# A change to a kernel

A Trainium2 kernel in raw Bass. Each change is traced through the code before it is run; then its result is given, and at the end why.

## The inputs

From the reference program:

~~~python
D_MODEL = 1024
BATCH = 1
SEQ = 512
DEPTH = 2
DEC_BATCH = 8
DEC_SEQ = 4
PAST_LEN = 256
PAGE_SIZE = 128
PLE_DIM = 256
GLA_HEADS = 4
GLA_DK = 64
GLA_DV = 128
GLA_RANK = 16
GLA_GATE_NORM = 16.0
MLSTM_HEADS = 4
MLSTM_DQK = 64
MLSTM_DV = 128
MLSTM_FGATE_BIAS = 3.0
DIFF_HEADS = 4
DIFF_DQK = 64
DIFF_DV = 2 * DIFF_DQK
ROT_DIM = DIFF_DQK // 4
ROPE_THETA = 500000.0
Q_BLOCK = 128
CHUNK = 64
D_FF = -(-8 * D_MODEL // (3 * 256)) * 256
EPS = 1e-6
N_BRANCH = 3
GLA_VW = GLA_HEADS * GLA_DV
MLSTM_VW = MLSTM_HEADS * MLSTM_DV
DIFF_VW = DIFF_HEADS * DIFF_DV
MIX_V = GLA_VW + MLSTM_VW + DIFF_VW
IN_SPLITS = (GLA_HEADS * GLA_DK, GLA_HEADS * GLA_DK, GLA_VW, GLA_VW, GLA_RANK,
             MLSTM_HEADS * MLSTM_DQK, MLSTM_HEADS * MLSTM_DQK, MLSTM_VW, MLSTM_VW, 2 * MLSTM_HEADS,
             2 * DIFF_HEADS * DIFF_DQK, 2 * DIFF_HEADS * DIFF_DQK, DIFF_VW)
D_IN = sum(IN_SPLITS)
kernel_name = 'hybrid_gla_mlstm_diffattn_decode_step'
~~~

The reference program's inputs, by name, type and shape:

~~~text
x_prompt: float32 [1, 512, 1024]
x_sample: float32 [8, 4, 1024]
cache_k: float32 [2, 20, 128, 8, 64]
cache_v: float32 [2, 20, 128, 4, 128]
state_gla: float32 [2, 8, 4, 64, 128]
state_mlstm_c: float32 [2, 8, 4, 64, 128]
state_mlstm_n: float32 [2, 8, 4, 64]
state_mlstm_m: float32 [2, 8, 4]
page_table: int32 [8, 2]
p_prompt: float32 [2, 1, 512, 256]
p_sample: float32 [2, 8, 4, 256]
g_mix: float32 [2, 1024]
w_in: float32 [2, 1024, 4632]
w_gla_gk: float32 [2, 16, 256]
b_gla_gk: float32 [2, 256]
g_gla_norm: float32 [2, 128]
b_mlstm_if: float32 [2, 8]
g_mlstm_norm: float32 [2, 128]
diff_lambda: float32 [2, 4, 64]
g_diff_norm: float32 [2, 128]
w_branch: float32 [2, 1536, 1024]
w_gate: float32 [2, 1024, 3072]
w_out: float32 [2, 1024, 1024]
g_ffn: float32 [2, 1024]
w_ffn_gate: float32 [2, 1024, 2816]
w_ffn_up: float32 [2, 1024, 2816]
w_ffn_down: float32 [2, 2816, 1024]
g_ple: float32 [2, 1024]
w_ple_gate: float32 [2, 1024, 1024]
w_ple_proj: float32 [2, 256, 1024]
g_final: float32 [1024]
~~~

## The kernel

This version passes the check below. Parts that the changes do not touch are left out, as marked.

~~~python
from contextlib import ExitStack
import concourse.bass as bass
from concourse import mybir
F32 = mybir.dt.float32
F32R = mybir.dt.float32r
I32 = mybir.dt.int32
ALU = mybir.AluOpType
ACT = mybir.ActivationFunctionType
AX = mybir.AxisListType
P = 128
D = 1024
KD = D // P
SEQ, DEC_BATCH, DEC_SEQ = 512, 8, 4
NS = DEC_BATCH * DEC_SEQ
T = SEQ + NS
HALF = T // 2
PT = SEQ // P
TILES = [P] * PT + [NS]
DEPTH = 2
PAGE, PAGES = 128, 2
HEADS, DK, DV = 4, 64, 128
# ... lines 22 to 30 left out
COL_GLA, COL_LR, COL_ML, COL_IF, COL_DF = 0, 1536, 1552, 3088, 3096
RAW, SPLIT = 4, 2
KMAX = 8
DOWN_K = [(0, 6), (6, 6), (12, 5), (17, 5)]
class Steps:
    def __init__(self, eng, sem):
        self.eng, self.sem, self.n = eng, sem, 0
    def __call__(self, ins):
        ins.then_inc(self.sem, 1)
        self.n = self.n + 1
        self.eng.wait_ge(self.sem, self.n)
class Between:
    def __init__(self, piece, total):
        self.piece, self.total, self.n = piece, total, 0
# ... lines 45 to 52 left out
        self.layer = 0
# ... lines 54 to 81 left out
def halves(ap):
    return ap.rearrange("p (h n) -> p h n", h=2)
def program(nc, a, c, o):
    ctx = ExitStack()
    with ctx:
# ... lines 87 to 94 left out
            def put(self, name, shape, dt=F32):
                n = 4
                for s in shape[1:]:
                    n *= s
                n = (n + 31) // 32 * 32
                assert self.used + n <= self.size, (name, self.used + n, self.size)
                t = nc.alloc_sbuf_tensor_at(name, shape, dt, offset=self.at + self.used)
                self.used += n
                return t
            def again(self, skip=0):
                return Area(self.at + skip, self.size - skip)
# ... lines 106 to 118 left out
        BLK = T * 4
        fixed = area(10624)
        identR = fixed.put("identR", [P, P], F32R)
        ones = fixed.put("ones", [P, P])
# ... lines 123 to 138 left out
        gains = Alternate([fixed.put(f"gains{i}", [P, 3, KD]) for i in range(2)])
# ... lines 140 to 151 left out
        rB = area(BLK).put("rB", [P, T])
# ... lines 153 to 159 left out
        a_A, a_B, a_MG = (area(8 * BLK) for _ in range(3))
# ... lines 161 to 165 left out
        xH, xL = put2("xH", xs, [P, KD, T], F32R), put2("xL", xs, [P, KD, T], F32R, KD * BLK)
# ... lines 167 to 169 left out
        tail = Area(a_VM.at, a_VM.size + a_T.size)
# ... lines 171 to 180 left out
        A = a_A.again().put("A", [P, 8, T])
# ... lines 182 to 192 left out
        sq0 = a_MG.again().put("sq0", [P, 3, T])
# ... lines 194 to 242 left out
        t = a_MG.again()
# ... lines 244 to 249 left out
        t = tail.again()
# ... lines 251 to 253 left out
        hidH, hidL = put2("hidH", hid_area, [P, KF, T], F32R), put2("hidL", hid_area, [P, KF, T], F32R, KF * BLK)
        t = tail.again(4 * BLK)
        sq2 = t.put("sq2", [P, 3, T])
        e_g = tail.again(6 * BLK).put("e_g", [P, 2, T])
# ... lines 258 to 263 stand in the diff
        G = ctx.enter_context(nc.psum_tensor("G", [P, 2, 2, 512], F32))
        M = ctx.enter_context(nc.psum_tensor("M", [P, 4, 512], F32))
        def out2(slot):
            return G[:, slot, :, 0:HALF]
        M01 = M[:, 0:2, 0:HALF]
        M23 = M[:, 2:4, 0:HALF]
        class Semaphores:
            pass
        s, sems = Semaphores(), []
        def signals(names):
            new = [ctx.enter_context(nc.semaphore(n)) for n in names.split()]
# ... lines 275 to 280 stand in the diff
        s.rreset_in, s.trig_in = signals("rreset_in trig_in")
        s.gst_in, s.mst_in, s.ptok_in = signals("gst_in mst_in ptok_in")
        s.gstore, s.mstore, s.kstore = signals("gstore mstore kstore")
        s.vstore, s.spilled, s.h_back, s.h_back2 = signals("vstore spilled h_back h_back2")
        s.w_in0, s.w_in1, s.w_in2 = signals("w_in0 w_in1 w_in2")
        s.w_in3, s.wh_split, s.wl_split = signals("w_in3 wh_split wl_split")
        s.chunk_done, s.out_taken = signals("chunk_done out_taken")
        s.xh_ready, s.xl_ready, s.sq_ready = signals("xh_ready xl_ready sq_ready")
        s.sq_used, s.stat_ps, s.r_ready = signals("sq_used stat_ps r_ready")
# ... lines 290 to 304 left out
        s.rsign_ps, s.io_in2 = signals("rsign_ps io_in2")
# ... lines 306 to 318 left out
        s.w_in = [s.w_in0, s.w_in1, s.w_in2, s.w_in3]
        s.page = [s.page0, s.page1, s.page2, s.page3]
        s.vpage = [s.vpage0, s.vpage1, s.vpage2, s.vpage3]
        def past(sem):
            return now.layer * per_layer[sem.num]
        per_layer = {x.num: PER_LAYER[x.name] for x in sems if x.name in PER_LAYER}
        CONSTS = 15
# ... lines 326 to 334 stand in the diff
            for dst, src in ((ones, "ones"), (epsc, "epsc"),
                             (gmask, "gmask"), (smask, "smask"), (sbig, "sbig"), (sneg, "sneg"), (sel, "sel"),
                             (selp, "selp"), (seqm, "seqm"), (sign, "sign")):
# ... lines 338 to 385 stand in the diff
                                   ("merge0", 12, 16), ("merge1", 12, 16), ("merge2", 12, 16), ("out", 8, 8),
                                   ("ffn", 2 * KF, 2 * KF), ("down", 4 * KD, KD), ("ple", 10, 16)):
            CHUNK[name], OUT[name] = cc, oo
            cc, oo = cc + chunks, oo + outs
        CHUNK, OUT = Numbers(CHUNK, cc), Numbers(OUT, oo)
        TOK = {"gv": 0, "kd": 5, "mv": 10, "mk": 15, "dv": 20, "dk": 25, "page": 30}
        def load_chunk(sp, n, view, src):
            if n >= RAW:
                sp.wait_ge(s.wl_split, n - (RAW - 1))
            sp.dma_start(view(raw[n % RAW]), src).then_inc(s.w_in[n % RAW], 16)
        def high_chunk(act, n, kb=KD):
            act.wait_ge(s.w_in[n % RAW], w_count(n, 0, 4))
            if n >= SPLIT:
                act.wait_ge(s.chunk_done, n - (SPLIT - 1))
            act.activation(wH[n % SPLIT][:, 0:kb, :], raw[n % RAW][:, 0:kb, :], ACT.Copy).then_inc(s.wh_split, 1)
        def low_chunk(pool, n, kb=KD):
            pool.wait_ge(s.wh_split, n + 1)
            for part in (slice(0, kb // 2), slice(kb // 2, kb)):
                turned = pool.tensor_tensor(wL[n % SPLIT][:, part, :], raw[n % RAW][:, part, :],
                                            wH[n % SPLIT][:, part, :].bitcast(F32), ALU.subtract)
            turned.then_inc(s.wl_split, 1)
        def both_loop(pool, name, count=12, per=4):
            base = CHUNK[name]
            with pool.Fori(0, count // per) as i:
                for j in range(per):
                    n = base + j
                    pool.wait_ge(s.w_in[n % RAW], w_count(n, i, per))
                    pool.wait_ge(s.chunk_done, n + per * i - (SPLIT - 1))
                    for k in (0, KD // 2):
                        half = slice(k, k + KD // 2)
# ... lines 416 to 419 left out
                    for k in (0, KD // 2):
                        half = slice(k, k + KD // 2)
                        turned = pool.tensor_tensor(wL[n % SPLIT][:, half, :], raw[n % RAW][:, half, :],
                                                    wH[n % SPLIT][:, half, :].bitcast(F32), ALU.subtract)
                    turned.then_inc(s.wl_split, 1)
# ... lines 425 to 429 left out
        def load_loop(sp, name, count, kb, source, per=4, first=0):
            base = CHUNK[name]
            def turn(i, start):
                for j in range(per):
                    n = base + j + per * i
                    if start + j >= RAW:
                        sp.wait_ge(s.wl_split, n - (RAW - 1))
                    k = kb(j)
                    sp.dma_start(raw[(base + j) % RAW][:, 0:k, :], source(i, j)).then_inc(s.w_in[(base + j) % RAW], 16)
            with sp.Fori(first, count // per) as i:
                turn(i, RAW)
        def high_loop(act, name, count, per=4):
# ... lines 442 to 444 left out
            with act.Fori(1, count // per) as i:
                for j in range(per):
                    n = base + j
                    act.wait_ge(s.w_in[n % RAW], w_count(n, i, per))
                    act.wait_ge(s.chunk_done, n + per * i - (SPLIT - 1))
                    act.activation(wH[n % SPLIT][:, :, :], raw[n % RAW][:, :, :], ACT.Copy).then_inc(s.wh_split, 1)
        def low_loop(pool, name, count, kb, per=4, first=0):
            base = CHUNK[name]
            with pool.Fori(first, count // per) as i:
                for j in range(per):
                    n = base + j
                    pool.wait_ge(s.wh_split, n + 1 + per * i)
                    pool.tensor_tensor(wL[n % SPLIT][:, 0:kb(j), :], raw[n % RAW][:, 0:kb(j), :],
                                       wH[n % SPLIT][:, 0:kb(j), :].bitcast(F32), ALU.subtract).then_inc(s.wl_split, 1)
        def blocks_product(pe, n, slot, hi, lo, blocks, start, stop):
            for at, (wk, xk) in enumerate(blocks):
                for w, x in ((wH, hi), (wH, lo), (wL, hi)):
                    for half in range(2):
                        mm = pe.matmul(G[:, slot, half, 0:HALF], w[n % SPLIT][:, wk, :],
                                       x[:, xk, half * HALF:(half + 1) * HALF],
                                       start=(start and at == 0 and w is wH and x is hi),
                                       stop=(stop and at == len(blocks) - 1 and w is wL))
            return mm
        def panel_chunk(pe, n, out, hi, lo, i=0, per=0, before=None):
            pe.wait_ge(s.wl_split, n + 1 + per * i)
            if out >= 2 or per:
                pe.wait_ge(s.out_taken, out - 1 + per * i)
            blocks = [(k, k) for k in range(KD)]
            if before is None:
                mm = blocks_product(pe, n, out % 2, hi, lo, blocks, True, True)
            else:
                for k in range(KD):
                    before(k)
                    mm = blocks_product(pe, n, out % 2, hi, lo, blocks[k:k + 1], k == 0, k == KD - 1)
            mm.then_inc(s.chunk_done, 1)
        def panel_piece(pe, name, at):
            j, part = at // 4, at % 4
            n, out = CHUNK[name] + j, OUT[name] + j
            if part == 0:
                pe.wait_ge(s.wl_split, n + 1)
                pe.wait_ge(s.out_taken, out - 1)
            mm = blocks_product(pe, n, out % 2, xH, xL, [(2 * part, 2 * part), (2 * part + 1, 2 * part + 1)],
                                part == 0, part == 3)
            if part == 3:
                mm.then_inc(s.chunk_done, 1)
        def panel_loop(pe, name, count, hi, lo, first=0, per=4):
            base, out = CHUNK[name], OUT[name]
            for j in range(first, per if first else 0):
                panel_chunk(pe, base + j, out + j, hi, lo)
            with pe.Fori(1 if first else 0, count // per) as i:
                for j in range(per):
                    panel_chunk(pe, base + j, out + j, hi, lo, i, per)
        def x_high(act, n, k, sq, gain, h_ready=None):
            if h_ready is not None:
                act.wait_ge(h_ready, past(h_ready) + k + 1)
            act.activation(xH[:, k, :], h[:, k, :], ACT.Copy, scale=gain[:, k:k + 1]).then_inc(s.xh_ready, 1)
            if k >= 3:
                act.wait_ge(s.sq_used, past(s.sq_used) + (KD - 1) * n + k - 2)
            act.activation(sq[:, k % 2 if k else 2, :], h[:, k, :], ACT.Square).then_inc(s.sq_ready, 1)
        def add_square(eng, n, k, sq):
            eng.wait_ge(s.sq_ready, past(s.sq_ready) + KD * n + k + 1)
            if k > 1:
                eng.wait_ge(s.sq_used, past(s.sq_used) + (KD - 1) * n + k - 1)
            eng.tensor_tensor(sq[:, 2, :], sq[:, 2, :], sq[:, k % 2, :], ALU.add).then_inc(s.sq_used, 1)
        def x_low(dve, n, k, gain):
            dve.wait_ge(s.xh_ready, past(s.xh_ready) + KD * n + k + 1)
            dve.scalar_tensor_tensor(out=xL[:, k, :], in0=h[:, k, :], scalar=gain[:, k:k + 1],
                                     in1=xH[:, k, :].bitcast(F32), op0=ALU.mult,
                                     op1=ALU.subtract).then_inc(s.xl_ready, 1)
        def norm_factor(act, step, n):
# ... lines 515 to 524 stand in the diff
        def to_tokens_pe(pe, first, blocks, fill=None):
            for i, n in enumerate(TILES):
                if fill is not None and i >= 2:
                    fill(1)
                if first + i >= 2:
                    pe.wait_ge(s.tok_copied, past(s.tok_copied) + first + i - 1)
                for m, src in enumerate(blocks):
                    mm = pe.transpose(M[0:n, 2 + (first + i) % 2, m * P:(m + 1) * P], src[:, i * P:i * P + n], ident[:, :])
                mm.then_inc(s.tok_ps, 1)
        def to_tokens_act(act, first, dst, cols, shape=None):
            for i, n in enumerate(TILES):
                act.wait_ge(s.tok_ps, past(s.tok_ps) + first + i + 1)
                src = M[0:n, 2 + (first + i) % 2, 0:cols]
                if shape:
                    src = src.rearrange("p (h v) -> p h v", h=shape)
                act.activation(dst(i, n), src, ACT.Copy).then_inc(s.tok_copied, 1)
# ... lines 541 to 551 left out
        def branch_squares(act, b):
            for hd in range(HEADS):
                act.activation(rO[b][:, hd, :], oraw[b][:, hd, :], ACT.Square).then_inc(s.bn_sq, 1)
        def branch_factors(act, b):
# ... lines 556 to 559 left out
            for q, pair in enumerate((slice(0, 2), slice(2, 4))):
                act.wait_ge(s.bn_ln, past(s.bn_ln) + b * HEADS + 2 * (q + 1))
                act.activation(rO[b][:, pair, :], rO[b][:, pair, :], ACT.Exp, scale=-0.5).then_inc(s.bn_r, 1)
        PAIRS = (slice(0, 2), slice(2, 4))
        def branch_high(act, b, q):
            act.wait_ge(s.bn_o, past(s.bn_o) + 2 * b + q + 1)
            act.activation(oH[b][:, PAIRS[q], :], oraw[b][:, PAIRS[q], :], ACT.Copy).then_inc(s.bn_h, 1)
# ... lines 567 to 577 left out
        def branch2_high(act, q, cols):
            act.wait_ge(s.bn_o, past(s.bn_o) + 4 + q + 1)
            act.activation(oH[2][:, ALL[q], cols], oraw[2][:, ALL[q], cols], ACT.Copy).then_inc(s.bn_h, 1)
        def branch2_scaled(dve, q, cols):
            dve.wait_ge(s.bn_r, past(s.bn_r) + 4 + q + 1)
            dve.scalar_tensor_tensor(out=oraw[2][:, ALL[q], cols], in0=oraw[2][:, ALL[q], cols], scalar=ghead[:, 2:3],
                                     in1=rO[2][:, ALL[q], cols], op0=ALU.mult, op1=ALU.mult).then_inc(s.bn_o, 1)
# ... lines 585 to 591 left out
        def branch_low(dve, step, b, q):
            dve.wait_ge(s.bn_o, past(s.bn_o) + 2 * b + q + 1)
            dve.wait_ge(s.bn_h, past(s.bn_h) + 2 * b + q + 1)
            step(dve.tensor_tensor(oL[b][:, PAIRS[q], :], oraw[b][:, PAIRS[q], :], oH[b][:, PAIRS[q], :].bitcast(F32),
                                   ALU.subtract))
            if q:
                dve.sem_inc(s.bn_l, 1)
        def take(dve, out, dst):
            dve.wait_ge(s.chunk_done, out - OUT["gla"] + CHUNK["gla"] + 1)
            dve.tensor_tensor(halves(dst), out2(out % 2), halves(rB[:, :]), ALU.mult).then_inc(s.out_taken, 1)
# ... lines 602 to 611 left out
        lo64 = [slice(0, DK), slice(DK, P)]
        def engines_of(layer):
            def at(x):
                return x[layer:layer + 1]
            last = layer == DEPTH - 1
            def layer_sp(sp):
# ... lines 618 to 630 stand in the diff
                for j in range(2):
                    sp.dma_start(bif[32 + 32 * j:32 + 32 * j + HEADS, :],
                                 at(a["b_mlstm_if"])[:, HEADS * j:HEADS * (j + 1)].rearrange("o p -> p o")).then_inc(s.par_in, 16)
                sp.dma_start(wgk[:, :], at(a["w_gla_gk"]).rearrange("o r e -> (o r) e")).then_inc(s.par_in, 16)
                sp.dma_start(lamv[:, :, :], at(a["diff_lambda"]).partition_broadcast(P).rearrange("p o r d -> p (o r) d")
                             ).then_inc(s.par_in, 16)
                sp.dma_start(lamc[:, :], at(c["lamc"]).rearrange("o p n -> (o p) n")).then_inc(s.par_in, 16)
                sp.dma_start(m_in[:, :], at(a["state_mlstm_m"]).rearrange("o b h -> h (o b)")).then_inc(s.par_in, 16)
                load_loop(sp, "gla", 12, lambda j: KD, lambda i, j: win[:, :, bass.ds(COL_GLA + 4 * P * i + P * j, P)], first=1)
                n = CHUNK["small"]
                sp.wait_ge(s.wl_split, n - (RAW - 1))
# ... lines 642 to 648 stand in the diff
                sp.dma_start(g_reset[:, :], c["greset"]).then_inc(s.greset_in, 16)
                sp.dma_start(r_reset[:, :], c["rreset"]).then_inc(s.rreset_in, 16)
                for q in range(2):
                    sp.dma_start(g_Sin[lo64[q], :, :, :], at(a["state_gla"])[:, :, q:HEADS:2].rearrange(
                        "o b p d v -> d (o b) p v")).then_inc(s.gst_in, 16)
                load_loop(sp, "ml", 12, lambda j: KD, lambda i, j: win[:, :, bass.ds(COL_ML + 4 * P * i + P * j, P)])
                load_df = Between(lambda j: load_chunk(sp, CHUNK["df"] + j, lambda r: r[:, :, :],
                                                       win[:, :, COL_DF + P * j:COL_DF + P * (j + 1)]), 12)
# ... lines 657 to 804 left out
            def gla_act(act, step):
# ... lines 806 to 812 left out
                for m in range(2):
                    act.wait_ge(s.g_b_ready, past(s.g_b_ready) + m + 1)
                    act.activation(g_E[:, m, :], g_b[:, m, :], ACT.Exp, scale=1.0 / 16).then_inc(s.g_e, 1)
                act.wait_ge(s.g_v_ready, past(s.g_v_ready) + 1)
                act.wait_ge(s.g_e, past(s.g_e) + 2)
                act.activation(g_b[:, :, :], g_b[:, :, :], ACT.Exp, scale=-1.0 / 16).then_inc(s.g_e, 1)
                act.activation(g_v[:, :, :], g_v[:, :, :], ACT.Exp, scale=1.0 / 16).then_inc(s.g_e, 1)
# ... lines 820 to 824 left out
                act.activation(A[:, 4:8, :], A[:, 4:8, :], ACT.Silu).then_inc(s.bn_gate, 1)
                for i in range(PT):
                    act.wait_ge(s.g_o_ps, past(s.g_o_ps) + i + 1)
                    act.activation(oraw[0][:, :, i * P:(i + 1) * P], M[:, 1, :].rearrange("p (h t) -> p h t", h=HEADS),
                                   ACT.Copy).then_inc(s.g_o, 1)
                act.wait_ge(s.g_o_ps, past(s.g_o_ps) + PT + 1)
                act.activation(oraw[0][:, :, SEQ:T], M[:, 1, 0:HEADS * NS].rearrange("p (h t) -> p h t", h=HEADS),
                               ACT.Copy).then_inc(s.g_o, 1)
# ... lines 833 to 836 left out
                step(act.activation(r_es[:, :], r_m[:, SEQ:T], ACT.Exp, scale=-1.0))
                act.activation(r_en, r_m[:, :], ACT.Exp, scale=-1.0).then_inc(s.ml_ex, 1)
                to_tokens_act(act, TOK["mv"], lambda i, n: mv[0:n, i, :, 0:DV], HEADS * DV, HEADS)
                to_tokens_act(act, TOK["mk"], lambda i, n: m_kT[0:n, i, :, :], HEADS * DK, HEADS)
                branch_squares(act, 0)
            def gla_dve(dve, step):
                def ml_out(n):
                    if n == 0:
# ... lines 845 to 851 stand in the diff
                for at_row, rows in ((0, RANK), (32, HEADS), (64, HEADS)):
                    ins = dve.tensor_tensor(halves(small[at_row:at_row + rows, :]), ps[at_row:at_row + rows],
                                            halves(rB[at_row:at_row + rows, :]), ALU.mult)
                    if at_row < 64:
                        step(ins)
                ins.then_inc(s.out_taken, 1)
                lambda_late(dve, step)
                for m, bank in enumerate((M01, M23)):
                    dve.wait_ge(s.gz_abs, past(s.gz_abs) + m + 1)
                    step(dve.tensor_scalar(halves(g_E[:, m, :]), bank, bgk[:, m:m + 1], 0.0, ALU.add, ALU.min))
# ... lines 862 to 865 left out
                step(dve.tensor_tensor(g_E[:, :, :], g_E[:, :, :], g_v[:, :, :], ALU.subtract))
                dve.wait_ge(s.greset_in, past(s.greset_in) + 16)
                for m in range(2):
                    dve.tensor_tensor_scan(g_b[:, m, :], g_reset[:, :], g_E[:, m, :], 0.0, ALU.mult,
                                           ALU.add).then_inc(s.g_b_ready, 1)
# ... lines 871 to 888 left out
                dve.tensor_tensor(A[:, 2:4, :], A[:, 2:4, :], g_v[:, :, :], ALU.mult).then_inc(s.g_kd, 1)
# ... lines 890 to 928 left out
                def masked(i):
# ... lines 930 to 932 left out
                    dve.tensor_tensor(g_A[:, i % 2, :, :],
                                      M[:, 0, :].rearrange("p (h t) -> p h t", h=HEADS),
                                      gmask[:, :].unsqueeze(1).to_broadcast([P, HEADS, P]), ALU.mult).then_inc(s.g_at, 1)
                masked(0)
                for n in range(NCH):
# ... lines 938 to 950 left out
                    dve.scalar_tensor_tensor(out=g_S[:, n, 1, :], in0=g_S[:, n - 1, 1, :], scalar=g_dec[:, 1, n:n + 1],
                                             in1=ps[:, 1, :], op0=ALU.mult, op1=ALU.add).then_inc(s.g_s, 1)
# ... lines 953 to 966 left out
                dve.tensor_tensor(g_As[:, :, :], M[0:NS, 0, 0:HEADS * NS].rearrange("p (h t) -> p h t", h=HEADS),
                                  smask[:, :].unsqueeze(1).to_broadcast([NS, HEADS, NS]), ALU.mult).then_inc(s.g_at, 1)
# ... lines 969 to 971 left out
                for b in range(DEC_BATCH):
# ... lines 973 to 977 left out
                    dve.scalar_tensor_tensor(out=g_Sin[:, b, 1, :], in0=g_Sin[:, b, 1, :], scalar=g_dec[:, 1, n:n + 1],
                                             in1=ps[:, 1, :], op0=ALU.mult, op1=ALU.add).then_inc(s.g_s, 1)
# ... lines 980 to 985 left out
            def gla_pe(pe, fill, fill_next):
                pe.wait_ge(s.out_taken, OUT["gla"] + 12)
                to_tokens_pe(pe, TOK["gv"], [gvf[:, m, :] for m in range(4)])
                pe.wait_ge(s.out_taken, OUT["small"] + 1)
# ... lines 990 to 1070 left out
                pe.wait_ge(s.out_taken, OUT["ml"] + 12)
# ... lines 1072 to 1074 left out
            def mlstm_act(act, step):
                act.wait_ge(s.out_taken, OUT["ml"] + 2)
                for q in range(2):
                    act.activation(m_qz[lo64[q], q:HEADS:2, :], B[lo64[q], 0:2, :], ACT.Copy).then_inc(s.ml_qz, 1)
# ... lines 1079 to 1081 left out
                for i, n in enumerate(TILES):
# ... lines 1083 to 1089 left out
                    if i:
                        act.wait_ge(s.ml_t_ps, past(s.ml_t_ps) + i)
                        act.activation(oraw[1][:, :, (i - 1) * P:i * P], M[:, 2, :].rearrange("p (h t) -> p h t", h=HEADS),
                                       ACT.Copy).then_inc(s.ml_o, 1)
# ... lines 1094 to 1096 left out
            def mlstm_dve(dve, step):
                def df_out(n):
# ... lines 1099 to 1104 left out
                    dve.wait_ge(s.chunk_done, CHUNK["df"] + n + 1)
# ... lines 1106 to 1108 left out
                    dve.sem_inc(s.out_taken, 1)
# ... lines 1110 to 1126 left out
                for bank, j0, j1 in ((0, 0, 2), (1, 2, 3)):
                    cols = M[:, bank, 0:20 * (j1 - j0)].rearrange("p (j i k) -> p j i k", j=j1 - j0, i=5)
# ... lines 1129 to 1133 left out
                for p in range(2):
# ... lines 1135 to 1141 left out
                    dve.tensor_copy(m_dec[:, p, 4:12], ps[:, 1, SEQ + DEC_SEQ - 1 - HALF:HALF:DEC_SEQ]).then_inc(s.ml_wi, 1)
# ... lines 1143 to 1333 left out
            def attention_act(act, step, gates):
# ... lines 1335 to 1412 left out
                act.activation(rO[2][:, :, SEQ:T], M[:, 0, 0:HEADS * NS].rearrange("p (h t) -> p h t", h=HEADS), ACT.Ln,
                               scale=1.0 / DV, bias=epsc[:, 0:1]).then_inc(s.bn_ln, 1)
# ... lines 1415 to 1498 left out
            def attention_pe(pe, fill):
# ... lines 1500 to 1574 left out
                for g in range(2):
# ... lines 1576 to 1625 left out
                    pe.transpose(M[:, 1, 3 * P:4 * P], d_o[:, :], ident[:, :]).then_inc(s.sp_tok, 1)
# ... lines 1627 to 1631 left out
            def gate_sigmoid(act, b, m):
                act.wait_ge(s.u_lin, past(s.u_lin) + KD * b + m + 1)
                act.activation(u_g[:, m % 2, :], u_g[:, m % 2, :], ACT.Tanh, scale=0.5).then_inc(s.u_sig, 1)
            def merge_output(dve, step, b, at):
# ... lines 1636 to 1638 left out
                if kind < 2:
                    if at == 0 and b == 0:
                        dve.wait_ge(s.tok_copied, past(s.tok_copied) + TOK["dv"] + 5)
                    dve.wait_ge(s.chunk_done, n + kind + 1)
                    if done >= 2:
                        dve.wait_ge(s.u_mul, past(s.u_mul) + done - 1)
                    dve.tensor_tensor(halves(u), out2(out % 2), halves(rB[:, :]), ALU.mult).then_inc(s.u_lin, 1)
                    dve.wait_ge(s.u_lin, past(s.u_lin) + done + 1)
                    dve.sem_inc(s.out_taken, 1)
# ... lines 1648 to 1651 left out
                else:
                    dve.wait_ge(s.chunk_done, n + 3)
                if b == 0:
                    step(dve.scalar_tensor_tensor(out=halves(MG[:, m, :]), in0=halves(u), scalar=1.0, in1=out2(out % 2),
                                                  op0=ALU.add, op1=ALU.mult))
                    dve.sem_inc(s.out_taken, 1)
                    dve.sem_inc(s.u_mul, 1)
                else:
                    step(dve.scalar_tensor_tensor(out=halves(u), in0=halves(u), scalar=1.0, in1=out2(out % 2),
                                                  op0=ALU.add, op1=ALU.mult))
                    dve.sem_inc(s.out_taken, 1)
                    dve.tensor_tensor(MG[:, m, :], MG[:, m, :], u, ALU.add).then_inc(s.mg_ready, 1)
                    dve.wait_ge(s.mg_ready, past(s.mg_ready) + KD * (b - 1) + m + 1)
                    dve.sem_inc(s.u_mul, 1)
            def merge_piece(pe, b, at):
# ... lines 1667 to 1669 left out
                if part == 0:
                    pe.wait_ge(s.wl_split, n + 1)
# ... lines 1672 to 1682 left out
                if begin:
                    pe.wait_ge(s.out_taken, out - 1)
                mm = blocks_product(pe, n, out % 2, hi, lo, blocks, begin, end)
                if end:
                    mm.then_inc(s.first_done if kind == 2 and o == 0 else s.chunk_done, 1)
            def merged_high(act, m):
                if m == 0:
                    act.wait_ge(s.chunk_done, CHUNK["merge2"])
                act.wait_ge(s.mg_ready, past(s.mg_ready) + KD + m + 1)
                act.activation(mH[:, m, :], MG[:, m, :], ACT.Copy, scale=0.5).then_inc(s.mh_ready, 1)
            def merged_low(dve, m):
                if m == 0:
                    dve.wait_ge(s.chunk_done, CHUNK["merge2"])
                dve.wait_ge(s.mh_ready, past(s.mh_ready) + m + 1)
                dve.scalar_tensor_tensor(out=mL[:, m, :], in0=MG[:, m, :], scalar=0.5, in1=mH[:, m, :].bitcast(F32),
                                         op0=ALU.mult, op1=ALU.subtract).then_inc(s.ml_split, 1)
            def add_to_h(dve, n, name, sem, gain, sq, per=1, last=lambda: None):
                if n == 1:
                    dve.wait_ge(s.h_back, past(s.h_back) + 16)
                for m in range(KD):
                    if n == 1 and m == KD // 2:
                        dve.wait_ge(s.h_back2, past(s.h_back2) + 16)
                    dve.wait_ge(s.chunk_done, CHUNK[name] + per * (m + 1))
                    dve.tensor_tensor(halves(h[:, m, :]), out2((OUT[name] + m) % 2), halves(h[:, m, :]), ALU.add).then_inc(sem, 1)
                    dve.wait_ge(sem, past(sem) + m + 1)
                    dve.sem_inc(s.out_taken, 1)
# ... lines 1709 to 1726 left out
            def embed_act(act):
                act.wait_ge(s.p_copied, past(s.p_copied) + 1)
                act.wait_ge(s.kstore, past(s.kstore) + 16 * 5)
                act.activation(pH[:, :, :], p_raw[:, :, :], ACT.Copy).then_inc(s.ph_ready, 1)
            def embed_dve(dve, step):
# ... lines 1732 to 1737 left out
                dve.tensor_tensor(pL[:, :, :], p_raw[:, :, :], pH[:, :, :].bitcast(F32), ALU.subtract).then_inc(s.pl_ready, 1)
            def ffn_act(act):
                base = CHUNK["ffn"]
                def high(j, i):
                    n = base + j
                    act.wait_ge(s.w_in[n % RAW], w_count(n, i, 4))
                    act.wait_ge(s.chunk_done, n + 4 * i - (SPLIT - 1))
                    act.activation(wH[n % SPLIT][:, :, :], raw[n % RAW][:, :, :], ACT.Copy).then_inc(s.wh_split, 1)
# ... lines 1746 to 1748 left out
                def hidden(u, at):
                    act.wait_ge(s.f_hid, past(s.f_hid) + at + 1)
                    blk = hidH[:, at:at + 1, :] if isinstance(at, int) else hidH[:, bass.ds(at, 1), :]
                    act.activation(blk.rearrange("p o n -> p (o n)"), f_u[:, u, :], ACT.Copy).then_inc(s.fh_ready, 1)
# ... lines 1753 to 1768 left out
            def ffn_dve(dve):
                base, out = CHUNK["ffn"], OUT["ffn"]
                def unit(u, at):
                    dve.wait_ge(s.chunk_done, base + 2 * at + 1)
                    dve.tensor_tensor(halves(f_g[:, u, :]), out2(out % 2), halves(rB[:, :]), ALU.mult).then_inc(s.f_lin, 1)
                    dve.wait_ge(s.f_lin, past(s.f_lin) + at + 1)
                    dve.sem_inc(s.out_taken, 1)
                    dve.wait_ge(s.chunk_done, base + 2 * at + 2)
                    dve.tensor_tensor(halves(f_u[:, u, :]), out2((out + 1) % 2), halves(rB[:, :]), ALU.mult
                                      ).then_inc(s.out_taken, 1)
                    dve.wait_ge(s.out_taken, out + 2 * at + 2)
                    dve.wait_ge(s.f_silu, past(s.f_silu) + at + 1)
                    dve.tensor_tensor(f_u[:, u, :], f_u[:, u, :], f_g[:, u, :], ALU.mult).then_inc(s.f_hid, 1)
                def low(u, at):
# ... lines 1783 to 1785 left out
                    dve.tensor_tensor(lo.rearrange("p o n -> p (o n)"), f_u[:, u, :],
                                      hi.rearrange("p o n -> p (o n)").bitcast(F32), ALU.subtract).then_inc(s.fl_ready, 1)
# ... lines 1788 to 1797 left out
            def ple_act(act):
                base = CHUNK["ple"]
                for at in range(2, 2 + KD + 2):
# ... lines 1801 to 1805 left out
                    if m >= 0:
# ... lines 1807 to 1813 left out
                        else:
                            if m == 0:
                                act.wait_ge(s.gain_in, past(s.gain_in) + 2 * 16 * 3)
                            now.next(lambda: x_high(act, 0, m, sq0, gains[:, 0, :]))
            def proj_output(dve, m):
                dve.wait_ge(s.proj_done, past(s.proj_done) + m + 1)
                dve.tensor_copy(halves(e_p[:, m, :]), out2((OUT["ple"] + m) % 2)).then_inc(s.proj_taken, 1)
                dve.wait_ge(s.proj_taken, past(s.proj_taken) + m + 1)
                dve.sem_inc(s.out_taken, 1)
            def ple_dve(dve, step):
                out = OUT["ple"]
                for m in range(KD):
                    dve.wait_ge(s.chunk_done, CHUNK["ple"] + 2 + m + 1)
                    if m >= 2:
                        dve.wait_ge(s.e_mul, past(s.e_mul) + m - 1)
                    dve.tensor_tensor(halves(e_g[:, m % 2, :]), out2((out + m) % 2), halves(rB[:, :]), ALU.mult).then_inc(s.e_lin, 1)
                    dve.wait_ge(s.e_lin, past(s.e_lin) + m + 1)
                    dve.sem_inc(s.out_taken, 1)
# ... lines 1832 to 1836 left out
                    dve.tensor_tensor(h[:, m, :], h[:, m, :], e_p[:, m, :], ALU.add).then_inc(s.h_ple, 1)
                if not last:
                    now.next(lambda: x_low(dve, 0, KD - 1, gains[:, 0, :]))
            def proj_pe(pe):
                for q in range(2):
                    n = CHUNK["ple"] + q
                    pe.wait_ge(s.wl_split, n + 1)
                    for o_at in range(4):
                        out = OUT["ple"] + 4 * q + o_at
                        pe.wait_ge(s.out_taken, out - 1)
# ... lines 1847 to 1849 left out
                    pe.sem_inc(s.chunk_done, 1)
            def down_pe(pe):
                def output(m, i, per):
                    for j, (k0, kb) in enumerate(DOWN_K):
                        n = CHUNK["down"] + 4 * m + j
                        pe.wait_ge(s.wl_split, n + 1 + 4 * per * i)
                        if per == 0 and m == 0:
                            pe.wait_ge(s.fl_ready, past(s.fl_ready) + k0 + kb)
                        if j == 0:
                            pe.wait_ge(s.out_taken, OUT["down"] + m - 1 + per * i)
                        mm = blocks_product(pe, n, (OUT["down"] + m) % 2, hidH, hidL, [(k, k0 + k) for k in range(kb)],
                                            j == 0, j == 3)
                        mm.then_inc(s.chunk_done, 1)
# ... lines 1863 to 1879 left out
            def layer_act(act, step):
# ... lines 1881 to 1899 left out
                act.wait_ge(s.wl_split, CHUNK["out"])
# ... lines 1901 to 1906 left out
                for m in range(KD):
                    if m < KD - SPLIT:
                        high_chunk(act, CHUNK["out"] + SPLIT + m)
                    else:
                        high_chunk(act, CHUNK["ffn"] + m - (KD - SPLIT))
                    x_high(act, 1, m, sq1, gains[:, 1, :], s.h_mix)
                high_chunk(act, CHUNK["ffn"] + 2)
                norm_factor(act, step, 1)
                ffn_act(act)
                for n in range(SPLIT, 4 * KD + SPLIT):
                    if n < 4 * KD:
                        high_chunk(act, CHUNK["down"] + n, DOWN_K[n % 4][1])
                    else:
                        high_chunk(act, CHUNK["ple"] + n - 4 * KD)
                    if n % 4 == 1 and n > SPLIT:
                        x_high(act, 2, n // 4 - 1, sq2, gains[:, 2, :], s.h_ffn)
                for n in range(2, 4):
                    high_chunk(act, CHUNK["ple"] + n)
                norm_factor(act, step, 2)
                ple_act(act)
            def layer_pe(pe):
                def stats_between(k):
                    if k == 2:
# ... lines 1930 to 1940 stand in the diff
                gla_pe(pe, Between(lambda n: panel_piece(pe, "ml", n), 48), fill_df)
                mlstm_pe(pe, fill_df)
                fill = Between(lambda n: merge_piece(pe, n // 48, n % 48), 3 * 48)
                attention_pe(pe, fill)
                embed_pe(pe)
                fill.rest()
                panel_chunk(pe, CHUNK["out"], OUT["out"], mH, mL, before=lambda k: pe.wait_ge(s.ml_split, past(s.ml_split) + k + 1))
                for m in range(1, KD):
                    panel_chunk(pe, CHUNK["out"] + m, OUT["out"] + m, mH, mL)
                panel_chunk(pe, CHUNK["ffn"], OUT["ffn"], xH, xL, before=x_there(pe, 1))
                stats(pe, 1, sq1)
                panel_chunk(pe, CHUNK["ffn"] + 1, OUT["ffn"] + 1, xH, xL)
                panel_loop(pe, "ffn", 2 * KF, xH, xL, 2)
# ... lines 1954 to 1956 left out
                stats(pe, 2, sq2)
                for m in range(KD):
                    panel_chunk(pe, CHUNK["ple"] + 2 + m, OUT["ple"] + KD + m, xH, xL, before=x_there(pe, 2) if m == 0 else None)
# ... lines 1960 to 1991 left out
        def final_act(act):
            for i, n in ((0, P), (PT, NS)):
                cols = slice(0, PT) if n == P else slice(PT, PT + 1)
                act.wait_ge(s.stat_ps, past(s.stat_ps) + 1)
                act.activation(y_r[0:n, cols], G[0:n, 1, 0, cols], ACT.Ln, scale=1.0 / D, bias=epsc[0:n, 0:1]).then_inc(s.y_ln, 1)
            for i, n in ((0, P), (PT, NS)):
                cols = slice(0, PT) if n == P else slice(PT, PT + 1)
                act.wait_ge(s.y_ln, 2)
                act.activation(y_r[0:n, cols], y_r[0:n, cols], ACT.Exp, scale=-0.5).then_inc(s.r_ready, 1)
            act.wait_ge(s.r_ready, past(s.r_ready) + 2)
            for at, i in enumerate(Y_ORDER):
                n = TILES[i]
                act.wait_ge(s.y_ps, at + 1)
                act.activation(io_tok[0:n, i, 0:512], y_bank(i, 0)[0:n, :], ACT.Copy, scale=y_r[0:n, i:i + 1]).then_inc(s.y_act, 1)
# ... lines 2006 to 2012 left out
        def final_square(act, k):
            if k >= 3:
                act.wait_ge(s.sq_used, past(s.sq_used) + k - 2)
            act.activation(sq0[:, k % 2 if k else 2, :], h[:, k, :], ACT.Square).then_inc(s.sq_ready, 1)
            act.activation(y_f[:, k, :], h[:, k, :], ACT.Copy, scale=gfin[:, k:k + 1]).then_inc(s.y_ready, 1)
# ... lines 2018 to 2024 left out
        def final_pe(pe):
            pe.wait_ge(s.out_taken, OUT["gla"])
# ... lines 2027 to 2030 left out
            pe.wait_ge(s.sq_used, past(s.sq_used) + KD - 1)
# ... lines 2032 to 2040 left out
        def final_sp(sp):
            for at, i in enumerate(Y_ORDER):
# ... lines 2043 to 2046 left out
                sp.dma_start(dst, io_tok[0:n, i, :]).then_inc(s.io_out, 16)
# ... lines 2048 to 2101 left out
def constants():
# ... lines 2103 to 2120 left out
    half = DK // 8
# ... lines 2122 to 2162 left out
~~~

## The check

Each version is built for the chip and then run in the instruction-level simulator with its race detector on. The run must end, and the outputs must be finite and agree with the reference within bounds. A version can fail by a data race, a semaphore race, a deadlock, NaN or inf, wrong values, a read of memory that it has not written, or a refusal by the build. The simulator fills memory that was never written with NaN and refuses most reads of bytes that still belong to an earlier tile.

## Change 1, to the kernel above

~~~diff
--- before.py
+++ after.py
@@ -258,6 +258,8 @@
         e_p = a_A.again().put("e_p", [P, KD, T])
         ident = identR[:, :].bitcast(F32)
         consts_in = tail.again().put("consts_in", [P, 4, P])
+        gain_rows = tail.again(4 * P * 4).put("gain_rows", [3 * KD, P])
+        sq_start = a_MG.again().put("sq_start", [P, KD, T])
         io_tok = Area(a_A.at, 2 * 8 * BLK).put("io_tok", [P, 5, D])
         y_f = x_first.again().put("y_f", [P, KD, T])
         spill = o["spill"]
@@ -275,6 +277,7 @@
             sems.extend(new)
             return new
         s.const_in, s.io_in, s.io_turned, s.io_copied, s.io_out = signals("const_in io_in io_turned io_copied io_out")
+        s.io_in3, s.io_in4, s.gain_turned, s.gain_ready = signals("io_in3 io_in4 gain_turned gain_ready")
         s.mask_in, s.mask_ready = signals("mask_in mask_ready")
         s.y_ready, s.y_ps, s.y_ln, s.y_act, s.y_dve = signals("y_ready y_ps y_ln y_act y_dve")
         s.gain_in, s.par_in, s.greset_in = signals("gain_in par_in greset_in")
@@ -326,9 +329,21 @@
         def start_sp(sp):
             sp.dma_start(consts_in[:, 0, :], c["ident"]).then_inc(s.mask_in, 16)
             prompt = a["x_prompt"].rearrange("a (i p) d -> p (a i) d", p=P)
-            sp.dma_start(io_tok[:, 0:PT, 0:D // 2], prompt[:, :, 0:D // 2]).then_inc(s.io_in, 16)
+            win = a["w_in"][0:1].rearrange("o (k p) e -> p (o k) e", p=P)
+            def quarter(q, landed):
+                cols = slice(q * D // 4, (q + 1) * D // 4)
+                sp.dma_start(io_tok[:, 0:PT, cols], prompt[:, :, cols]).then_inc(landed, 16)
+            def chunk(j):
+                load_chunk(sp, CHUNK["gla"] + j, lambda r: r[:, :, :], win[:, :, COL_GLA + P * j:COL_GLA + P * (j + 1)])
+            quarter(0, s.io_in)
             sp.dma_start(io_tok[0:NS, PT, :], a["x_sample"].rearrange("b t d -> (b t) d")).then_inc(s.io_in, 16)
-            sp.dma_start(io_tok[:, 0:PT, D // 2:D], prompt[:, :, D // 2:D]).then_inc(s.io_in2, 16)
+            chunk(0)
+            quarter(1, s.io_in2)
+            quarter(2, s.io_in3)
+            chunk(1)
+            quarter(3, s.io_in4)
+            chunk(2)
+            chunk(3)
         def consts_sp(sp):
             for j, src in enumerate(("big", "neg", "rot")):
                 sp.dma_start(consts_in[:, 1 + j, :], c[src]).then_inc(s.const_in, 16)
@@ -338,48 +353,91 @@
                 sp.dma_start(dst[:], c[src]).then_inc(s.const_in, 16)
             sp.dma_start(gfin[:, :], a["g_final"].rearrange("(k p) -> p k", p=P)).then_inc(s.const_in, 16)
             sp.dma_start(pages[:, :], a["page_table"].rearrange("(o b) n -> o (b n)", o=1)).then_inc(s.const_in, 16)
+        def turned_block(k):
+            return M[:, 2 * (k % 2):2 * (k % 2) + 2, :].rearrange("p b n -> p (b n)")[:, 0:T]
+        def start_turn(pe, k):
+            if k % 2 == 0 and k:
+                pe.wait_ge((s.io_in2, s.io_in3, s.io_in4)[k // 2 - 1], 16)
+            if k >= 2:
+                pe.wait_ge(s.io_copied, k - 1)
+                pe.wait_ge(s.xl_ready, k - 1)
+            for i, n in enumerate(TILES):
+                bank, col = (2 * (k % 2) + i // PT, (i % PT) * P)
+                pe.transpose(M[:, bank, col:col + n], io_tok[0:n, i, k * P:(k + 1) * P],
+                             ident[0:n, 0:n]).then_inc(s.io_turned, 1)
+        def start_block(pe, n, k):
+            if k == 0:
+                pe.wait_ge(s.wl_split, n + 1)
+            pe.wait_ge(s.xl_ready, k + 1)
+            mm = blocks_product(pe, n, n % 2, xH, xL, [(k, k)], k == 0, k == KD - 1)
+            if k == KD - 1:
+                mm.then_inc(s.chunk_done, 1)
         def start_pe(pe):
+            pe.wait_ge(s.mask_ready, 1)
+            pe.wait_ge(s.gain_in, 16 * 3)
+            pe.transpose(G[:, 1, 1, 0:3 * KD], gain_rows[:, :], ident[0:3 * KD, 0:3 * KD]).then_inc(s.gain_turned, 1)
             pe.wait_ge(s.io_in, 2 * 16)
-            pe.wait_ge(s.mask_ready, 1)
-            for k in range(KD):
-                if k == KD // 2:
-                    pe.wait_ge(s.io_in2, 16)
-                if k >= 2:
-                    pe.wait_ge(s.io_copied, 2 * (k - 1))
-                for i, n in enumerate(TILES):
-                    bank, col = (2 * (k % 2) + i // PT, (i % PT) * P)
-                    pe.transpose(M[:, bank, col:col + n], io_tok[0:n, i, k * P:(k + 1) * P],
-                                 ident[0:n, 0:n]).then_inc(s.io_turned, 1)
+            for k in range(4):
+                start_turn(pe, k)
+            for k in range(4):
+                start_block(pe, 0, k)
+                start_turn(pe, 4 + k)
+            for n, k in ((0, 4), (0, 5), (1, 0), (0, 6), (1, 1), (0, 7)):
+                start_block(pe, n, k)
+            for k in range(2, KD):
+                start_block(pe, 1, k)
         def start_dve(dve):
-            dve.wait_ge(s.mask_in, 16)
-            dve.tensor_copy(identR[:, :], consts_in[:, 0, :]).then_inc(s.mask_ready, 1)
+            dve.wait_ge(s.gain_turned, 1)
+            dve.tensor_copy(gains[:, :, :], G[:, 1, 1, 0:3 * KD].rearrange("p (j k) -> p j k", j=3)).then_inc(s.gain_ready, 1)
             for k in range(KD):
                 dve.wait_ge(s.io_turned, 5 * (k + 1))
-                dve.tensor_copy(h[:, k, 0:SEQ], M[:, 2 * (k % 2), :]).then_inc(s.io_copied, 1)
-                dve.tensor_copy(h[:, k, SEQ:T], M[:, 2 * (k % 2) + 1, 0:NS]).then_inc(s.io_copied, 1)
+                dve.tensor_copy(h[:, k, :], turned_block(k)).then_inc(s.io_copied, 1)
                 if k == 0:
-                    dve.wait_ge(s.gain_in, 16 * 3)
-                else:
-                    x_low(dve, 0, k - 1, gains[:, 0, :])
-            x_low(dve, 0, KD - 1, gains[:, 0, :])
+                    dve.wait_ge(s.gain_ready, 1)
+                dve.wait_ge(s.xh_ready, k + 1)
+                dve.scalar_tensor_tensor(out=xL[:, k, :], in0=turned_block(k), scalar=gains[:, 0, k:k + 1],
+                                         in1=xH[:, k, :].bitcast(F32), op0=ALU.mult,
+                                         op1=ALU.subtract).then_inc(s.xl_ready, 1)
+            for k in (6, 7):
+                start_square_sum(dve, k)
             dve.wait_ge(s.const_in, 16 * CONSTS)
             dve.tensor_copy(ident8[:, :].rearrange("p (j x) -> p j x", j=4),
                             consts_in[:, 0, :].rearrange("p (j x) -> p j x", j=4)[:, :, 0:2 * DEC_SEQ])
             dve.tensor_copy(bigR[:, :], consts_in[:, 1, :])
             dve.tensor_copy(negR[:, :], consts_in[:, 2, :]).then_inc(s.mask_ready, 1)
+            for n in range(2):
+                dve.wait_ge(s.chunk_done, n + 1)
+                dve.tensor_copy(halves(A[:, n, :]), out2(n)).then_inc(s.out_taken, 1)
+        def start_square_sum(eng, k):
+            eng.wait_ge(s.sq_ready, k + 1)
+            if k > 1:
+                eng.wait_ge(s.sq_used, k - 1)
+            eng.tensor_tensor(sq_start[:, 0, :], sq_start[:, 0, :], sq_start[:, k, :], ALU.add).then_inc(s.sq_used, 1)
         def start_act(act):
-            act.wait_ge(s.gain_in, 16 * 3)
+            for j, n in enumerate(("g_mix", "g_ffn", "g_ple")):
+                act.dma_start(gain_rows[KD * j:KD * (j + 1), :],
+                              a[n][0:1].rearrange("o (k p) -> (o k) p", p=P)).then_inc(s.gain_in, 16)
+            act.wait_ge(s.mask_in, 16)
+            act.activation(identR[:, :], consts_in[:, 0, :], ACT.Copy).then_inc(s.mask_ready, 1)
+            def square(k):
+                act.wait_ge(s.io_copied, k + 1)
+                act.activation(sq_start[:, k, :], h[:, k, :], ACT.Square).then_inc(s.sq_ready, 1)
+            act.wait_ge(s.gain_ready, 1)
             for k in range(KD):
-                act.wait_ge(s.io_copied, 2 * (k + 1))
-                x_high(act, 0, k, sq0, gains[:, 0, :])
-                if k in (1, 2):
-                    high_chunk(act, CHUNK["gla"] + k - 1)
+                act.wait_ge(s.io_turned, 5 * (k + 1))
+                act.activation(xH[:, k, :], turned_block(k), ACT.Copy, scale=gains[:, 0, k:k + 1]).then_inc(s.xh_ready, 1)
+                if k in (1, 4):
+                    high_chunk(act, CHUNK["gla"] + k // 4)
+                if k:
+                    square(k - 1)
+            square(KD - 1)
             act.wait_ge(s.const_in, 16 * CONSTS)
         def start_pool(pool):
-            for n in range(SPLIT):
-                low_chunk(pool, n)
-            for k in range(1, KD):
-                add_square(pool, 0, k, sq0)
+            low_chunk(pool, 0)
+            start_square_sum(pool, 1)
+            low_chunk(pool, 1)
+            for k in range(2, 6):
+                start_square_sum(pool, k)
             pool.wait_ge(s.const_in, 16 * CONSTS)
         CHUNK, OUT, cc, oo = {}, {}, 0, 0
         for name, chunks, outs in (("gla", 12, 12), ("small", 1, 1), ("ml", 12, 12), ("df", 12, 12),
@@ -515,10 +573,10 @@
             act.wait_ge(s.stat_ps, past(s.stat_ps) + n + 1)
             step(act.activation(halves(rB[:, :]), M01, ACT.Ln, scale=1.0 / D, bias=epsc[:, 0:1]))
             act.activation(rB[:, :], rB[:, :], ACT.Exp, scale=-0.5).then_inc(s.r_ready, 1)
-        def stats(pe, n, sq):
+        def stats(pe, n, sq, total=2):
             pe.wait_ge(s.sq_used, past(s.sq_used) + (KD - 1) * (n + 1))
             for half in range(2):
-                mm = pe.matmul(M[:, half, 0:HALF], ones[:, :], sq[:, 2, half * HALF:(half + 1) * HALF], start=True, stop=True)
+                mm = pe.matmul(M[:, half, 0:HALF], ones[:, :], sq[:, total, half * HALF:(half + 1) * HALF], start=True, stop=True)
             mm.then_inc(s.stat_ps, 1)
         def x_there(pe, n):
             return lambda k: pe.wait_ge(s.xl_ready, past(s.xl_ready) + KD * n + k + 1)
@@ -618,13 +676,12 @@
                 def load_gains(layer):
                     for j, n in enumerate(("g_mix", "g_ffn", "g_ple")):
                         sp.dma_start(gains[:, j, :], a[n][layer:layer + 1].rearrange("o (k p) -> p (o k)", p=P)).then_inc(s.gain_in, 16)
-                if layer == 0:
-                    load_gains(0)
                 win = at(a["w_in"]).rearrange("o (k p) e -> p (o k) e", p=P)
-                for j in range(4):
-                    load_chunk(sp, CHUNK["gla"] + j, lambda r: r[:, :, :], win[:, :, COL_GLA + P * j:COL_GLA + P * (j + 1)])
                 if layer == 0:
                     consts_sp(sp)
+                else:
+                    for j in range(4):
+                        load_chunk(sp, CHUNK["gla"] + j, lambda r: r[:, :, :], win[:, :, COL_GLA + P * j:COL_GLA + P * (j + 1)])
                 for j, n in enumerate(("g_gla_norm", "g_mlstm_norm", "g_diff_norm")):
                     sp.dma_start(ghead[:, j:j + 1], at(a[n]).rearrange("o p -> p o")).then_inc(s.par_in, 16)
                 sp.dma_start(bgk[:, :], at(a["b_gla_gk"]).rearrange("o (k p) -> p (o k)", p=P)).then_inc(s.par_in, 16)
@@ -642,7 +699,7 @@
                 for at_col, col in ((0, COL_LR), (32, COL_IF), (64, COL_IF + HEADS), (96, COL_IF)):
                     sp.dma_start(raw[n % RAW][:, :, at_col:at_col + 32], win[:, :, col:col + 32]).then_inc(s.w_in[n % RAW], 16)
                 if layer == 0:
-                    sp.wait_ge(s.io_copied, 2 * KD)
+                    sp.wait_ge(s.io_copied, KD)
                 else:
                     sp.wait_ge(s.h_ple, KD * layer)
                 sp.dma_start(spill, h[:, :, :]).then_inc(s.spilled, 16)
@@ -845,7 +902,9 @@
                         dve.wait_ge(s.spilled, past(s.spilled) + 16)
                     take(dve, OUT["ml"] + n, B[:, n, :] if n < 4 else mvf[:, n - 4, :] if n < 8 else B[:, n - 4, :])
                 taken = Between(ml_out, 12)
-                for n in range(12):
+                for n in range(0 if layer else 2, 12):
+                    if layer == 0 and n == 2:
+                        step(dve.tensor_tensor(A[:, 0:2, :], A[:, 0:2, :], rB[:, :].unsqueeze(1).to_broadcast([P, 2, T]), ALU.mult))
                     take(dve, OUT["gla"] + n, A[:, n, :] if n < 4 else gvf[:, n - 4, :] if n < 8 else A[:, n - 4, :])
                 dve.wait_ge(s.chunk_done, CHUNK["small"] + 1)
                 ps = out2(OUT["small"] % 2)
@@ -1930,11 +1989,16 @@
                         if layer == 0:
                             pe.wait_ge(s.const_in, 16 * CONSTS)
                             pe.matmul(M[:, 3, 0:2], consts_in[:, 3, :], ones[:, 0:2], start=True, stop=True).then_inc(s.rsign_ps, 1)
-                        stats(pe, 0, sq0)
+                            stats(pe, 0, sq_start, 0)
+                        else:
+                            stats(pe, 0, sq0)
                 n, out = CHUNK["gla"], OUT["gla"]
-                panel_chunk(pe, n, out, xH, xL, before=x_there(pe, 0))
-                panel_chunk(pe, n + 1, out + 1, xH, xL, before=stats_between)
-                panel_loop(pe, "gla", 12, xH, xL, 2)
+                if layer == 0:
+                    panel_chunk(pe, n + 2, out + 2, xH, xL, before=stats_between)
+                else:
+                    panel_chunk(pe, n, out, xH, xL, before=x_there(pe, 0))
+                    panel_chunk(pe, n + 1, out + 1, xH, xL, before=stats_between)
+                panel_loop(pe, "gla", 12, xH, xL, 2 if layer else 3)
                 pe.wait_ge(s.par_in, past(s.par_in) + 16 * 10)
                 panel_chunk(pe, CHUNK["small"], OUT["small"], xH, xL)
                 fill_df = Between(lambda n: panel_piece(pe, "df", n), 48)
~~~

### Trace

1. Inventory, in diff order.
 - New views: `gain_rows` [24,128] at tail+2048 and `sq_start` [P,8,T] in `a_MG`.
 - New semaphores: `io_in3`, `io_in4`, `gain_turned`, `gain_ready`.
 - `start_sp`: four 256-column quarters interleaved with weight chunks 0-3.
 - `start_pe`: gain transpose into `G[:,1,1,0:24]`, turns in M, products of chunks 0 and 1 in G slots 0 and 1.
 - `start_dve`: gains, `h`, `xL`, squares 6-7, `A[:,0:2]`.
 - `start_act`: gain DMAs, `identR`, `xH`, squares. `start_pool`: low chunks, squares 1-5.
 - `stats` takes `total`. Layer 0 loses its gain and first-chunk loads. The spill waits for `KD`. `gla_dve` starts at n=2 and scales A by `rB`. `layer_pe` starts at chunk 2.

2. Space. `sq_start` takes 8·544·4 = 17408 bytes, exactly `8 * BLK`, the size of `a_MG`. `gain_rows` takes 512 bytes behind the 2048 bytes of `consts_in`, so the two do not overlap. What else lies in `a_MG` is in omitted lines. The printed `g_reset` load comes after the wait for wl_split 12-3=9. Nine low chunks need high chunk 8, which waits for chunk_done 7, and the stats matmul lies inside chunk 2. That load therefore cannot overtake the squares.

3. Identity and gains. ACT waits for `mask_in` 16, writes `identR` and increments `mask_ready`. PE waits for `mask_ready` 1 and `gain_in` 48. Three ACT DMAs fill rows 0-7, 8-15 and 16-23, giving exactly 48. The transpose yields [128,24]. DVE waits for `gain_turned`, copies, then waits for `gain_ready` before using the scalar, which covers the same-engine read. DVE's later read of `consts_in[:,0,:]` lost its own `mask_in` wait, but `gain_turned` follows PE's `mask_ready` wait, which follows ACT's `mask_in` wait.

4. Quarters. k=0,1 use columns 0-255, with `io_in` 32 covering quarter 0 and the samples. k=2 waits for `io_in2`, k=4 for index 1 (`io_in3`), k=6 for index 2 (`io_in4`). Each odd k shares its quarter with the k before it. All blocks are covered.

5. M reuse. k=2 rewrites banks 0,1 after `io_copied` 1 and `xl_ready` 1. xL(0) waited for `xh_ready` 1, so ACT's read has ended too. k=7 needs both at 6, meaning block 5 of the same banks. `turned_block` reads 544 columns: 512 by the four prompt tiles and 32 by the sample tile. All of them are written.

6. Do two engines read one bank together? ACT's `xH` and DVE's `h` copy both wait only for `io_turned` 5(k+1), then read the same two banks. The Trainium skill's PSUM page says that even ScalarE-read against VectorE-read on one bank and quadrant raises a collision on silicon. Both accesses here are reads, so no value depends on their order. Whether the simulator's detector counts read against read is not shown by the code. This remains an open risk, present for all eight k.

7. Startup progress. PE turns 0-3, then `start_block(0,0)` waits for wl_split 1. ACT runs `high_chunk(0)` at k=1, which needs turn 1 and raw 0, and Pool follows. Turns 4-7 alternate with blocks 0-3. Chunk 1 high comes at ACT k=4. Pool's `start_square_sum(1)` needs sq_ready 2, given by ACT at k=2. Low chunk 1 follows, so block (1,0) can start. PE blocks (0,4), (0,5) need only DVE. No cycle appears.

8. Products. Slots 0 and 1 lie in different G banks, so interleaved groups do not clear each other's written-bits. The gain columns in `G[:,1,1]` are overwritten by (1,0), after `xl_ready` 1, which DVE gives after passing `gain_ready`.

9. Square sum. Pool k=1 needs sq_ready 2. Pool k=2..5 wait for sq_used 1..4. DVE k=6 waits for 5 and k=7 for 6. The total is 7 = `KD - 1`, which `stats` waits for. The sum sits in index 0, and `stats(..., sq_start, 0)` reads it. The per-layer totals remain eight squares and seven sums.

10. A against `io_tok`. They share bytes. DVE copies into `A[:,0,:]` after chunk_done 1, given after turn 7 on PE. The Trainium skill says matmuls complete in program order, so all reads of `io_tok` have ended.

11. Deferred scaling. Chunks 0 and 1 stay unscaled in A, then one multiply by broadcast `rB` restores the factor. Is the second copy complete before that read? Its `out_taken` increment has no direct DVE wait. PE chunk 2 waits for `out_taken` 1 only, so `r_ready` by itself does not prove copy 1 finished. The wait for `r_ready` and the DVE work ahead of `gla_dve` are in omitted lines, so an intervening completed step cannot be confirmed or excluded. This is a second, smaller race risk.

12. Moving stats into chunk 2. PE now needs wl_split 3 before stats. ACT must run high chunk 2 before `norm_factor`. That part of `layer_act` is left out. For norms 1 and 2 the printed code puts extra high chunks before `norm_factor`. High chunks 2 and 3 need chunk_done 1 and 2, both given by `start_pe`. M01 was last read for block 6, before xl_ready 7, which PE has passed.

13. Counts. `out_taken` gets 2 in start and 10 in layer 0, so 12 stays. `panel_loop` with first 3 runs chunk 3, then chunks 4-11. `mask_ready` still totals 2. `CONSTS` is 3+10+2 = 15. `io_copied` reaches 8, matching the spill wait. `w_in` increments per chunk are unchanged.

14. Weighing. Values, counts and startup progress hold on the printed lines. The riskiest new access is the paired ACT and DVE read of one M bank. Its later overwrite is closed by `pe.wait_ge(s.xl_ready, k - 1)`, while the read pair has no line ordering it. Next come the unguarded read of `A[:,1]` and the unseen order in `layer_act`. None is a certain failure, so a pass is the likelier forecast, with a race the main alternative.

Verdict before the run: it passes the check (chance of passing: 64 in 100).

### Result

The version failed with a data race.

~~~text
PsumBankConflict: PSUM bank conflict (core 0): Activation READ(M) and the earlier DVE READ(M) both use PSUM bank 4, partitions 0-31, and nothing orders them: the earlier instruction is DVE instruction #2 and engine Activation is only synchronized with DVE instructions through #1.
Prior Instruction I-18149 : DVE TensorCopy wait:S[io_turned]>=5 out=[dt.float32@h_82_set:[[4352, 128], [1, 544]]] in=[dt.float32@M_set:[[2048, 128], [1, 544]]]  update:S[io_copied]++1
Current Instruction I-3070 : ACT Activation wait:S[io_turned]>=5 out=[dt.float32r@xH0_91_set:[[4352, 128], [1, 544]]] in=[dt.float32@M_set:[[2048, 128], [1, 544]], 0, dt.float32@gains0_67_set:[[24, 128], [1, 1]], 0] func=ActivationFunctionType.Copy  update:S[xh_ready]++1
~~~

## Trying a fix

Step 6's risk: DVE I-18149 and ACT I-3070 both wait only for `io_turned` 5, then read `M` bank 4. ACT's new wait must become `io_copied` k+1; `xh_ready` already orders `xL`. Step 11's unguarded `A[:,1]` read gets its wait too.

~~~diff
--- before.py
+++ after.py
@@ -425,5 +425,5 @@
             act.wait_ge(s.gain_ready, 1)
             for k in range(KD):
-                act.wait_ge(s.io_turned, 5 * (k + 1))
+                act.wait_ge(s.io_copied, k + 1)
                 act.activation(xH[:, k, :], turned_block(k), ACT.Copy, scale=gains[:, 0, k:k + 1]).then_inc(s.xh_ready, 1)
                 if k in (1, 4):
@@ -905,4 +905,5 @@
                 for n in range(0 if layer else 2, 12):
                     if layer == 0 and n == 2:
+                        dve.wait_ge(s.out_taken, OUT["gla"] + 2)
                         step(dve.tensor_tensor(A[:, 0:2, :], A[:, 0:2, :], rB[:, :].unsqueeze(1).to_broadcast([P, 2, T]), ALU.mult))
                     take(dve, OUT["gla"] + n, A[:, n, :] if n < 4 else gvf[:, n - 4, :] if n < 8 else A[:, n - 4, :])
~~~

For each block the order becomes turn, DVE copy, ACT `xH`, DVE `xL`, so no two engines read its banks together. The copy of block k needs only the turn and the previous `xL`, so no cycle arises. `out_taken` 2 is reached by the two copies in `start_dve`; no count changes. What stays open is the left-out order in `layer_act` and the left-out tiles in `a_MG`, which this fault may have hidden. Chance of passing: 77 in 100.

The patched version passed the check.

The run confirms the `io_copied` order, which cures the reported conflict; ACT's one read of each block of `M` now comes after DVE's copy of it. The try's "must" is too strong: a DVE wait for `xh_ready` k+1 before the `h` copy would order the pair too. The patched version was not run on a chip. "`M` bank 4" is false: the message names PSUM bank 4, and `M` has banks 0 to 3. Calling the `A[:,1]` read "unguarded" guesses at left-out lines; the `out_taken` wait, not tested alone, may be extra order.

## Why change 1 failed

The deciding rule is in the Trainium skill's PSUM page: accesses by two engines to one bank and quadrant need an order, even read against read. In the earlier kernel `start_dve` alone read these blocks of `M`; ACT read `h` in SBUF after `io_copied`. A chip would be harmed when the reads overlap: the page measured a collision error and wrong read data for this pairing.

The trace in hindsight. Step 6 found the pair and the equal waits, then left it as "an open risk", and step 14 forecast a pass. Step 6's claim that "no value depends on their order" is false by the page that the step itself cited, where colliding readers mostly get wrong data. Its doubt about the detector gave too little weight to that page's rule, which counts reads against reads. At k=0 ACT's `gain_ready` wait covers only DVE's copy of the gains, and DVE's `wait_ge(s.xh_ready, k + 1)` stands after the `h` copy, so neither orders the pair.

Step 14 also said that none was "a certain failure". The order of the read pair is missing whatever the timing of the run. Step 9's eight squares and seven sums are the totals of one norm, not of a layer, which has three norms; the verdict does not turn on it.

Step 11's second suspicion, the copy into `A[:, 1, :]`, stays undecided: the first run reported the bank conflict, and the patched version carries a wait for it. Whether the left-out lines already order that read is not shown.

To carry over. When a change lets a second engine access a PSUM bank, look for a wait that orders it against every other engine's access to the same bank and quadrant, reads included. A wait placed between one engine's two reads protects only the later one.
